# A change to a kernel

A Trainium2 kernel in raw Bass for eight cores. Each change is traced through the code before it is run; then its result is given, and at the end why.

## The inputs

From the reference program:

~~~python
D_MODEL = 1024
BATCH = 16
SEQ = 256
DEPTH = 2
DEC_BATCH = 8
DEC_SEQ = 2048
PAST_LEN = 256
GRID_W = 64
N_CONV_LAYERS = (DEPTH + 1) // 2
N_ATTN_LAYERS = DEPTH // 2
SC_WIDTH = D_MODEL // 2
SC_KERNEL = 3
CF_WIDTH = D_MODEL // 2
CF_KERNEL = 31
GQA_HEADS = 8
GQA_KV_HEADS = 2
GQA_HEAD_DIM = 64
MLA_HEADS = 8
MLA_Q_LORA = 384
MLA_KV_LORA = 256
MLA_NOPE = 64
MLA_ROPE = 32
MLA_V = 64
FFN_HIDDEN = ((8 * D_MODEL // 3 + 255) // 256) * 256
ROPE_THETA = 10000.0
NORM_EPS = 1e-6
Q_BLOCK = 128
N_MOD = 6
CONV_IN = 3 * SC_WIDTH + 2 * CF_WIDTH
CONV_MIX = SC_WIDTH + CF_WIDTH
GQA_Q = GQA_HEADS * GQA_HEAD_DIM
GQA_KV = GQA_KV_HEADS * GQA_HEAD_DIM
ATTN_IN = GQA_Q + 2 * GQA_KV + MLA_Q_LORA + MLA_KV_LORA + MLA_ROPE
ATTN_MIX = GQA_Q + MLA_HEADS * MLA_V
def setup_inputs(seed: int = 0) -> dict:
    key = jax.random.key(seed)
    ks = iter(jax.random.split(key, 40))
    f32 = jnp.float32
    def nrm(shape, scale=1.0):
        return jax.random.normal(next(ks), shape, f32) * scale
    def gain(shape):
        return 1.0 + nrm(shape, 0.05)
    na, nc = N_ATTN_LAYERS, N_CONV_LAYERS
    return {
        "x_prompt": nrm((BATCH, SEQ, D_MODEL)),
        "x_sample": nrm((DEC_BATCH, DEC_SEQ, D_MODEL)),
        "cache_gqa_k": nrm((DEC_BATCH, na, PAST_LEN, GQA_KV_HEADS, GQA_HEAD_DIM)),
        "cache_gqa_v": nrm((DEC_BATCH, na, PAST_LEN, GQA_KV_HEADS, GQA_HEAD_DIM)),
        "cache_mla_ckv": nrm((DEC_BATCH, na, PAST_LEN, MLA_KV_LORA)),
        "cache_mla_krope": nrm((DEC_BATCH, na, PAST_LEN, MLA_ROPE)),
        "c": nrm((DEC_BATCH, D_MODEL)),
        "c_ctx": nrm((D_MODEL,)),
        "ada_w": nrm((DEPTH, D_MODEL, N_MOD * D_MODEL), 0.5 * D_MODEL ** -0.5),
        "ada_b": nrm((DEPTH, N_MOD * D_MODEL), 0.02),
        "norm_pre": gain((DEPTH, 2, D_MODEL)),
        "norm_post": gain((DEPTH, 2, D_MODEL)),
        "conv_w_in": nrm((nc, D_MODEL, CONV_IN), D_MODEL ** -0.5),
        "conv_sc_w": nrm((nc, SC_KERNEL, SC_WIDTH), SC_KERNEL ** -0.5),
        "conv_cf_b_in": nrm((nc, 2 * CF_WIDTH), 0.02),
        "conv_cf_dw_w": nrm((nc, CF_KERNEL, CF_WIDTH), CF_KERNEL ** -0.5),
        "conv_cf_dw_b": nrm((nc, CF_WIDTH), 0.02),
        "conv_cf_ln_g": gain((nc, CF_WIDTH)),
        "conv_cf_ln_b": nrm((nc, CF_WIDTH), 0.02),
        "conv_w_out": nrm((nc, CONV_MIX, D_MODEL), CONV_MIX ** -0.5),
        "conv_b_out": nrm((nc, D_MODEL), 0.02),
        "attn_w_in": nrm((na, D_MODEL, ATTN_IN), D_MODEL ** -0.5),
        "attn_q_norm": gain((na, GQA_HEAD_DIM)),
        "attn_k_norm": gain((na, GQA_HEAD_DIM)),
        "attn_q_a_norm": gain((na, MLA_Q_LORA)),
        "attn_w_q_b": nrm((na, MLA_Q_LORA, MLA_HEADS * (MLA_NOPE + MLA_ROPE)), MLA_Q_LORA ** -0.5),
        "attn_kv_a_norm": gain((na, MLA_KV_LORA)),
        "attn_w_kv_b": nrm((na, MLA_KV_LORA, MLA_HEADS * (MLA_NOPE + MLA_V)), MLA_KV_LORA ** -0.5),
        "attn_w_out": nrm((na, ATTN_MIX, D_MODEL), ATTN_MIX ** -0.5),
        "ffn_w_gate": nrm((DEPTH, D_MODEL, FFN_HIDDEN), D_MODEL ** -0.5),
        "ffn_w_up": nrm((DEPTH, D_MODEL, FFN_HIDDEN), D_MODEL ** -0.5),
        "ffn_w_down": nrm((DEPTH, FFN_HIDDEN, D_MODEL), FFN_HIDDEN ** -0.5),
    }
~~~

## The kernel

This version passes the check below. Parts that the changes do not touch are left out, as marked.

~~~python
import numpy as np
import concourse.bass as bass
import concourse.mybir as mybir
from concourse.bass_utils import run_bass_kernel_spmd
F32 = mybir.dt.float32
BF16 = mybir.dt.bfloat16
AF = mybir.ActivationFunctionType
ALU = mybir.AluOpType
D = 1024
NS = 2048
NP_ = 512
NT = NS + NP_
FF = 2816
NHC = FF // 128
EPS = 1e-6
THETA = 10000.0
NK = 256 + NT
ARENA0 = 16512
ARENA1 = 229344
PADS31 = [15 + 512 * i for i in range(4)] + [2078, 2349]
PADS3 = [1 + 512 * i for i in range(4)] + [2050, 2307]
FFN_GROUPS = [[(0, 0, 512, 0), (512, 512, 512, 0), (2048, 1024, 256, 1)],
              [(1024, 0, 512, 0), (1536, 512, 512, 0), (2304, 1024, 256, 1)]]
ATT_BLOCKS = [(gt, gi, lt, n, v) for gi, g in enumerate(FFN_GROUPS) for (gt, lt, n, v) in g]
LAT_BLOCKS = [b for b in ATT_BLOCKS if b[4] == 0]
CTX_BLOCKS = [b for b in ATT_BLOCKS if b[4] == 1]
CONV_BLOCKS = LAT_BLOCKS + CTX_BLOCKS
SWAP16 = [(i + 16) % 32 for i in range(32)]
SWAP8 = [i + 8 if i % 16 < 8 else i - 8 for i in range(32)]
def _heads():
    for who in ("g", "m"):
        for p in range(4):
            for blk in LAT_BLOCKS[:2] + [None] + LAT_BLOCKS[2:]:
                for hh in range(2):
                    yield who, p, 2 * p + hh, blk
HEADS = list(_heads())
LAT_NO = {b[0]: i for i, b in enumerate(LAT_BLOCKS)}
UNITS = []
# ... lines 39 to 45 left out
LAST_UNIT = {_u[0]: _n for _n, _u in enumerate(UNITS)}
FIRST_UNIT = {_u[0]: _n for _n, _u in reversed(list(enumerate(UNITS)))}
PREP = {}
# ... lines 49 to 52 left out
COLS = {}
NCOL = 0
# ... lines 55 to 59 left out
def _rope_consts():
# ... lines 61 to 64 left out
    for half in (32, 16):
        C = np.zeros((128, NS), np.float64)
        S = np.zeros((128, NS), np.float64)
# ... lines 68 to 77 left out
class Sig:
    def __init__(self, nc, name, marks):
        self.h = nc.alloc_semaphore(name)
        self.name = name
        self.n = 0
        self.known = marks.get(name)
        self.mine = {}
    def inc(self, key, by=1):
        self.n += by
        self.mine[key] = self.n
        return self.h, by
    def at(self, key):
        return self.h, (0 if self.known is None else self.known[key])
class Banks:
    def __init__(self, ids, book, of):
        self.ids = ids
        self.i = 0
        self.book = book
        self.of = of
        self.free = []
    def take(self, key, sig, sig_key, width=1):
        at = self.i % len(self.ids)
        b = self.ids[at]
        self.i += width
        self.free = []
        for k in range(b, b + width):
            if k in self.book and self.book[k] not in self.free:
                self.free.append(self.book[k])
            self.book[k] = (sig, sig_key)
        self.of[key] = b
        return b
class Riders:
    def __init__(self):
        self.queue = ([], [])
        self.live = []
        self.since = [0, 0]
        self.need = [0, 0]
        self.done = [0, 0]
    def push(self, gen, gap, lane=0):
        self.queue[lane].append((gen, gap))
    def tick(self, times=1):
        for _ in range(times):
            for lane in range(2):
                if self.queue[lane] and self.since[lane] >= self.need[lane]:
                    gen, self.need[lane] = self.queue[lane].pop(0)
                    self.live.append((gen, lane))
                    self.since[lane] = 0
                self.since[lane] += 1
            for gen, lane in list(self.live):
                if next(gen, "end") == "end":
                    self.live.remove((gen, lane))
                    self.done[lane] += 1
    def drain(self, upto=None):
        while (self.queue[0] or self.queue[1] or self.live) if upto is None else self.done[0] < upto:
            self.tick()
def idle(ticks):
    for _ in range(ticks):
        yield
def build_pass(marks):
    nc = bass.Bass("TRN2", target_bir_lowering=False)
    def din(name, shape):
        return nc.dram_tensor(name, list(shape), F32, kind="ExternalInput").ap()
    def dout(name, shape):
        return nc.dram_tensor(name, list(shape), F32, kind="ExternalOutput").ap()
# ... lines 142 to 167 left out
    nk_d = dout("nk", [128, NP_])
    nv_d = dout("nv", [128, 4, 128])
    nckv_d = dout("nckv", [128, 2, NP_])
    nkr_d = dout("nkr", [32, NP_])
    x_scr = nc.dram_tensor("x_scr", [3, 128, 8 * NT], F32).ap()
    def x_block(t, gt, n):
        return t[:, 8 * gt:8 * (gt + n)].rearrange("p (c n) -> p c n", c=8)
# ... lines 175 to 177 left out
    def sb(name, shape, dt, at=None):
        n_sb[0] += 1
        n = (int(np.prod(shape[1:])) * size[dt] + 63) // 64 * 64
        o = off[0] if at is None else at
        if at is None:
            off[0] += n
        assert o + n <= ARENA1, (name, o + n)
        return nc.alloc_sbuf_tensor_at("%s_%d" % (name, n_sb[0]), list(shape), dt, offset=o)
# ... lines 186 to 202 left out
    tmpf = [sb("tmpf%d" % i, [128, 512], F32) for i in range(4)]
# ... lines 204 to 207 left out
    krf = sb("krf", [128, 512], F32, at=S0 + 4096)
    P0 = off[0]
    iot = sb("iot", [128, 128], F32, at=P0)
    HB = [sb("HB%d" % i, [128, 8, 1280], BF16, at=P0 + i * 20480) for i in range(2)]
# ... lines 212 to 231 left out
    QM = HB
    o += 2 * 20480
    QG = [sb("QG%d" % i, [128, 4, 1280], BF16, at=o + i * 10240) for i in range(2)]
    rk = [sb("rk%d" % j, [128, 512], F32, at=o + j * 2048) for j in range(4)]
    vout = sb("vout", [128, 4, 128], F32, at=o + 8192)
    kout = sb("kout", [128, NP_], F32, at=o + 10240)
    ckvo = sb("ckvo", [128, 2, NP_], F32, at=o + 12288)
    o += 2 * 10240
    KG = sb("KG", [128, 4, NK], BF16, at=o)
    oKG = [sb("oKG%d" % i, [128, 4, 1280], BF16, at=o + i * 10240) for i in range(2)]; o += 4 * NK * 2
    VG = sb("VG", [128, 22, 192], BF16, at=o)
    wout1 = sb("wout1", [128, 8, D], BF16, at=o - 4 * NK * 2 + 20480); o += 22 * 192 * 2
    ckvT = sb("ckvT", [128, 2, NK], BF16, at=o); o += 2 * NK * 2
    KM = [sb("KM%d" % i, [96, NK], BF16, at=o + i * NK * 2) for i in range(4)]
# ... lines 246 to 256 left out
    nsw = [sb("nsw%d" % i, [128, 512], F32, at=NSW0 + i * 2048) for i in range(2)]
    o = X0
    VM = [sb("VM%d" % i, [128, 22, 192], BF16, at=o + i * 8448) for i in range(2)]; o += 2 * 8448
# ... lines 260 to 265 left out
    def cat1(kc, grp, lt, n):
        return QG[grp][:, kc, lt:lt + n] if kc < 4 else QM[grp][:, 2 * (kc - 4), lt:lt + n]
    def o1(c, grp, lt, n):
        return QM[grp][:, 2 * c + 1, lt:lt + n] if c < 4 else oKG[grp][:, c - 4, lt:lt + n]
    psum = nc.alloc_psum_tensor("psum", [128, 8, 512], F32)
    ps = [psum[:, i, :] for i in range(8)]
    book, of = {}, {}
    bk = Banks(range(6), book, of)
# ... lines 274 to 280 left out
    def cv(name, i=0):
        return colv[:, COLS[name] + i:COLS[name] + i + 1]
    def A_(l, s, c, v):
        return Acoef[:, l, s, c, v:v + 1]
    def B_(l, s, c, v):
        return mod[:, l, 3 * s * 8 + c, v:v + 1]
    def G_(l, s, c, v):
        return Gcoef[:, l, s, c, v:v + 1]
    sigs = []
    def sig(name):
        s = Sig(nc, name, marks)
        sigs.append(s)
        return s
# ... lines 294 to 341 left out
    km = sig("k_projected")
    ks = sig("k_stats_summed")
    ka = sig("k_act")
    kd = sig("k_dve")
# ... lines 346 to 348 left out
    o_st = sig("cache_out_stored")
# ... lines 350 to 355 left out
    qac = sig("q_act")
    qd = sig("q_dve")
# ... lines 358 to 370 left out
    for sub_layer, after in (((0, 0), (0, 1)), ((0, 1), (1, 0)), ((1, 0), (1, 1)), ((1, 1), None)):
# ... lines 372 to 374 left out
    GAP = {}
# ... lines 376 to 385 left out
    N_BEFORE = (6 + 6, 6 + 6 + 6 + 6)
    n_in = len(CONV_BLOCKS)
    def ada_slot(ng):
        return ng if ng < 8 else ng % 4
    def gap(no):
        return GAP[jobs[no][0]]
    def down_steps(l, gi):
        g = FFN_GROUPS[gi]
        if (l, gi) == (1, 1):
            return [(nch, [g[0], g[2]]) for nch in range(8)] + [(nch, [g[1]]) for nch in range(8)]
        return [(nch, g) for nch in range(8)]
    def norm_bank(no):
        if jobs[no][1] == (1, 1) and jobs[no][3][1]:
            return ba
        return bn1 if jobs[no][1] == (0, 0) and jobs[no][3][1] else bn
    def h_key(l, s, gt):
        return {(0, 0): "in", (0, 1): (0, 0), (1, 0): (0, 1), (1, 1): (1, 0)}[l, s], gt
    def out_pair(sub_layer, c, grp, lt, n):
        if sub_layer == (1, 0):
            if c < 4:
                return HB[grp][:, 2 * c + 1:2 * c + 4:2, lt:lt + n]
            return oKG[grp][:, c - 4:c - 2, lt:lt + n]
        return HB[grp][:, c:c + 2, lt:lt + n]
    def out_chunk(sub_layer, c, grp, lt, n):
        return o1(c, grp, lt, n) if sub_layer == (1, 0) else HB[grp][:, c, lt:lt + n]
# ... lines 411 to 415 left out
            def sums(part):
                bank = norm_bank(no)
                b = bank.take((key, part), nrs, (key, part, "ln"))
                for u in bank.free:
                    pe.wait_ge(*u[0].at(u[1]))
                for c in range(0, 8, 2):
                    pe.wait_ge(*nsq[part].at((key, c)))
                    buf = (nsqA, nsqB)[part][sq_i[part] % 4]
                    sq_i[part] += 1
                    for i in range(2):
                        m = pe.matmul(ps[b][:, :n], ones_b[:], buf[:, i, :n], start=(c + i == 0), stop=(c + i == 7))
                    m.then_inc(*nsm.inc((key, part, c)))
# ... lines 428 to 538 left out
        for bi, (gt, grp, lt, n, v) in enumerate(CONV_BLOCKS):
# ... lines 540 to 589 left out
        for bi in range(last + 1):
# ... lines 591 to 630 left out
        for bi, (gt, grp, lt, n, v) in enumerate(ATT_BLOCKS):
# ... lines 632 to 682 left out
        def latent_queries(bi):
            (gt, grp, lt, n, v) = ATT_BLOCKS[bi]
            pe.wait_ge(*qd.at(("qa", gt, 2)))
            if bi == 0:
                pe.wait_ge(*qb_ld.at("all"))
            for p in range(4):
                b = bq.take(("qn", gt, p), *((qac, ("qn", gt, p)) if p < 2 else (qd, ("qn", gt, p))))
                for u in bq.free:
                    pe.wait_ge(*u[0].at(u[1]))
                for kc in range(3):
                    i = pe.matmul(ps[b][:, :n], wqb[:, kc, p * 128:(p + 1) * 128], qab[bi % 2][:, kc, :n],
                                  start=(kc == 0), stop=(kc == 2))
                i.then_inc(*q2.inc(("qn", gt, p)))
            for c in range(2):
                b = bq.take(("qr", gt, c), qac, ("qr", gt, c))
                for u in bq.free:
                    pe.wait_ge(*u[0].at(u[1]))
                for kc in range(3):
                    i = pe.matmul(ps[b][:, :n], wqb[:, kc, 512 + c * 128:512 + (c + 1) * 128], qab[bi % 2][:, kc, :n],
                                  start=(kc == 0), stop=(kc == 2))
                i.then_inc(*q2.inc(("qr", gt, c)))
        pe.wait_ge(*qw_ld.at("all"))
        pe.wait_ge(*nrs.at((h_key(1, 0, 2304), 1, "ln")))
        for bi, (gt, grp, lt, n, v) in enumerate(ATT_BLOCKS):
            h = QM[grp]
            def project(key, w, c):
                for kc in range(8):
                    i = pe.matmul(ps[b][:, :n], w[:, kc, c * 128:(c + 1) * 128], h[:, kc, lt:lt + n], start=(kc == 0), stop=(kc == 7))
                i.then_inc(*qm.inc(key))
            def head_sums(c0):
                b = bq.take(("qst", gt, c0), qac, ("ln", gt, c0), 2)
                for u in bq.free:
                    pe.wait_ge(*u[0].at(u[1]))
                for c in (c0, c0 + 1):
                    pe.wait_ge(*qac.at(("sq", gt, c)))
                    pe.matmul(ps[b + c - c0][:, :n], blk64_b[:], sqb[0][:, c, :n], start=True, stop=True).then_inc(*qs.inc((gt, c)))
# ... lines 719 to 808 left out
    def early_norms(side, norm, last_norm):
        for no in range(len(jobs) - 3, len(jobs) - 1):
            side.push(norm(no), gap(no))
        side.push(last_norm(), 0, 1)
    def first_job(l, gi):
        return N_BEFORE[l] + 3 * gi
    def act_prog(act):
# ... lines 816 to 818 left out
        def squares(no, part, c, src):
            key, n = jobs[no][0], jobs[no][3][3]
            h = hist[part]
            if len(h) >= 4:
                act.wait_ge(*nsm.at(h[-4]))
            act.activation((nsqA, nsqB)[part][len(h) % 4][:, :, :n], src, AF.Square).then_inc(*nsq[part].inc((key, c)))
            h.append((key, part, c))
        def norm(no):
            key, sub_layer, after, (gt, grp, lt, n, v) = jobs[no]
            def rstd(part):
                act.wait_ge(*nsm.at((key, part, 6)))
                if no and jobs[no - 1][1 + part] is not None:
                    act.wait_ge(*(nx, nt)[part].at((jobs[no - 1][0], 7)))
                r = nrsb[part][:, :n]
                act.activation(r, ps[bn.of[(key, part)]][:, :n], AF.Ln, bias=epsc[:, 0:1], scale=1.0 / D).then_inc(*nrs.inc((key, part, "ln")))
                act.wait_ge(*nrs.at((key, part, "ln")))
                act.activation(r, r, AF.Exp, scale=-0.5).then_inc(*nrs.inc((key, part, "exp")))
# ... lines 836 to 934 left out
        for bi, (gt, grp, lt, n, v) in enumerate(CONV_BLOCKS):
# ... lines 936 to 981 left out
        for bi in range(len(CONV_BLOCKS)):
# ... lines 983 to 1005 left out
        for bi, (gt, grp, lt, n, v) in enumerate(ATT_BLOCKS):
# ... lines 1007 to 1041 left out
        def latent_queries(bi):
            (gt, grp, lt, n, v) = ATT_BLOCKS[bi]
            for p in range(2):
                act.wait_ge(*q2.at(("qn", gt, p)))
                for hh in range(2):
                    act.activation(QM[grp][0:64, 2 * p + hh, lt:lt + n], ps[bq.of[("qn", gt, p)]][64 * hh:64 * hh + 64, :n], AF.Copy
                                   ).then_inc(*qac.inc(("qn", gt, p)))
            for c in range(2):
                if bi:
                    act.wait_ge(*qd.at(("rp", ATT_BLOCKS[bi - 1][0], c)))
                    act.wait_ge(*qp.at(("r", ATT_BLOCKS[bi - 1][0], c)))
                act.wait_ge(*q2.at(("qr", gt, c)))
                act.activation(rpf[c][:, :n], ps[bq.of[("qr", gt, c)]][:, :n], AF.Copy).then_inc(*qac.inc(("qr", gt, c)))
        for bi, (gt, grp, lt, n, v) in enumerate(ATT_BLOCKS):
            before = ATT_BLOCKS[bi - 1][0]
            if bi == 0:
                act.wait_ge(*okr_st.at(2304))
                act.wait_ge(*kd.at(("rdone", 2304)))
                act.wait_ge(*kd.at(("cn", 2304, 1)))
                act.wait_ge(*km.at(("v", 2304)))
                act.wait_ge(*x_st[job_no[h_key(1, 0, 2304)] % 2].at(h_key(1, 0, 2304)))
                act.wait_ge(*nt.at((h_key(1, 0, 2304), 7)))
            for c in range(4):
                act.wait_ge(*qm.at(("q", gt, c)))
                if bi:
                    act.wait_ge(*qs.at((before, c)))
                    act.wait_ge(*qd.at(("QG", before, c)))
                    act.wait_ge(*qp.at(("q", before, c)))
                p = ps[bq.of[("q", gt, c)]][:, :n]
                act.activation(sqb[0][:, c, :n], p, AF.Square).then_inc(*qac.inc(("sq", gt, c)))
                act.activation(ntmp[c][:, :n], p, AF.Copy, scale=cv("qn")).then_inc(*qac.inc(("qf", gt, c)))
            def head_rstd(c0):
                act.wait_ge(*qs.at((gt, c0 + 1)))
                b = bq.of[("qst", gt, c0)]
                act.activation(qrs[:, c0:c0 + 2, :n], psum[:, b:b + 2, :n], AF.Ln, bias=epsc[:, 0:1], scale=1.0 / 64
                               ).then_inc(*qac.inc(("ln", gt, c0)))
                act.wait_ge(*qac.at(("ln", gt, c0)))
                act.activation(qrs[:, c0:c0 + 2, :n], qrs[:, c0:c0 + 2, :n], AF.Exp, scale=-0.5).then_inc(*qac.inc(("rs", gt, c0)))
            for c in range(3):
                act.wait_ge(*qm.at(("qa", gt, c)))
# ... lines 1082 to 1084 left out
                p = ps[bq.of[("qa", gt, c)]][:, :n]
                act.activation(sqb[1][:, c, :n], p, AF.Square).then_inc(*qac.inc(("sqa", gt, c)))
                act.activation(qaf[:, c, :n], p, AF.Copy).then_inc(*qac.inc(("qaf", gt, c)))
                if c == 0:
                    head_rstd(0)
# ... lines 1090 to 1093 left out
            act.activation(rsb[0][:, :n], ps[bq.of[("qast", gt)]][:, :n], AF.Ln, bias=epsc[:, 0:1], scale=1.0 / 384
                           ).then_inc(*qac.inc(("lna", gt)))
            act.wait_ge(*qac.at(("lna", gt)))
            act.activation(rsb[0][:, :n], rsb[0][:, :n], AF.Exp, scale=-0.5).then_inc(*qac.inc(("rsa", gt)))
        latent_queries(len(ATT_BLOCKS) - 1)
        act.wait_ge(*qd.at("all"))
        act.wait_ge(*o_st.at("all"))
        for u, (j, kc, (gt, grp, lt, n, v), first, last) in enumerate(UNITS):
            if u >= 4:
# ... lines 1103 to 1112 left out
    def dve_prog(dve):
# ... lines 1114 to 1116 left out
        def post(no, part):
# ... lines 1118 to 1121 left out
            for c in range(8):
# ... lines 1123 to 1126 left out
                dve.scalar_tensor_tensor(t, out_chunk((l, s), c, grp, lt, n), G_(l, s, c, v), nrsb[part][:, :n],
                                         ALU.mult, ALU.mult).then_inc(*ntp.inc((key, c)))
                dve.wait_ge(*ntp.at((key, c)))
                dve.tensor_tensor(x[:, c, :n], x[:, c, :n], t, ALU.add).then_inc(*nx.inc((key, c)))
                if c % 2:
                    yield
        def last_norm():
            yield from idle(20)
            yield from post(len(jobs) - 1, 1)
        def norm(no):
# ... lines 1137 to 1149 left out
            for c in range(8):
# ... lines 1151 to 1154 left out
                dve.scalar_tensor_tensor(t, x[:, c, :n], A_(l, s, c, v), nrsb[1][:, :n],
                                         ALU.mult, ALU.mult).then_inc(*nt.inc((key, c)))
                if c % 2:
                    yield
# ... lines 1159 to 1227 left out
        dve.wait_ge(*iota_ok.at(0))
        dve.tensor_scalar(ident_b[:], iot[:], 0.0, None, ALU.is_equal).then_inc(*const_ok.inc("all"))
        for ci in range(4):
            dve.memset(zpad[ci][:], 0.0).then_inc(*pad0.inc("z"))
        dve.wait_ge(*c_ld.at("all"))
        dve.wait_ge(*const_ok.at("all"))
        def taps(ci):
            for j in range(31):
                dve.tensor_scalar((dg, dgo)[ci % 2][:, j, :], ident_b[:], cv("dww", j * 4 + ci), None, ALU.mult
                                  ).then_inc(*dgs.inc(("dw", ci)))
# ... lines 1238 to 1240 left out
        dve.wait_ge(*pad0.at("z"))
        dve.wait_ge(*const_ok.at("all"))
        for no in range(n_in):
            side.push(norm(no), gap(no))
        last = len(CONV_BLOCKS) - 1
        for bi, (gt, grp, lt, n, v) in enumerate(CONV_BLOCKS):
            side.drain(bi + 1)
            for ci in range(4):
                side.tick()
                dve.wait_ge(*cact.at(("s", ci, bi)))
                dve.scalar_tensor_tensor(zpad[ci][:, PADS31[bi]:PADS31[bi] + n], ps[bk.of[("a", ci, bi)]][:, :n], cv("cfbin", ci),
                                         tmpf[ci][:, :n], ALU.add, ALU.mult).then_inc(*zg.inc((ci, bi)))
                side.tick()
            if bi == 0:
# ... lines 1255 to 1259 left out
        for ci in range(4):
# ... lines 1261 to 1266 left out
            elif ci == 2:
                for j in range(12):
                    dve.tensor_scalar(dg[:, j, :], ident_b[:], cv("scw", j % 3 * 4 + j // 3), None, ALU.mult).then_inc(*dgs.inc(("sc", j // 3)))
        side.drain()
        dve.wait_ge(*dwm.at((3, last)))
        dve.memset(ppad[:], 0.0).then_inc(*pad0.inc("p"))
        dve.wait_ge(*pad0.at("p"))
        def layer_norm(bi):
            (gt, grp, lt, n, v) = CONV_BLOCKS[bi]
            yield from idle(3)
            dve.wait_ge(*lna.at(("m", bi)))
            dve.tensor_tensor(nrsb[1][:, :n], rsb[0][:, :n], rsb[0][:, :n], ALU.mult).then_inc(*lnv.inc(("mm", bi)))
            yield
            dve.wait_ge(*lnv.at(("mm", bi)))
# ... lines 1281 to 1292 left out
            for ci in range(4):
                dve.wait_ge(*lnv.at(("sub", bi, ci)))
                dve.tensor_tensor(ntmp[ci][:, :n], ntmp[ci][:, :n], rsb[1][:, :n], ALU.mult).then_inc(*lnv.inc(("mul", bi, ci)))
            yield
            yield
        for bi in range(last + 1):
            side.push(layer_norm(bi), 4)
        for ci in range(4):
            if ci:
                dve.wait_ge(*scm.at((ci - 1, last)))
            for k in range(last + 3):
                if k <= last:
                    n = CONV_BLOCKS[k][3]
                    dve.wait_ge(*cin.at(("xa", ci, k)))
                    dve.wait_ge(*cact.at(("gc", ci, k)))
                    dve.tensor_tensor(ppad[:, PADS3[k]:PADS3[k] + n], ps[bk.of[("xa", ci, k)]][:, :n], tmpf[k % 2][:, :n],
                                      ALU.mult).then_inc(*pw.inc((ci, k)))
                if k >= 2:
                    bi = k - 2
                    (gt, grp, lt, n, v) = CONV_BLOCKS[bi]
                    dve.wait_ge(*scm.at((ci, bi)))
                    dve.wait_ge(*cact.at(("gb", ci, bi)))
                    dve.tensor_tensor(cat0[:, ci, gt:gt + n], ps[bk.of[("sc", ci, bi)]][:, :n], tmpf[2 + bi % 2][:, :n],
                                      ALU.mult).then_inc(*yaw.inc((ci, bi)))
                side.tick()
        side.drain()
        dve.wait_ge(*cin.at(("gb", 3, last)))
        wout(0, "cbout")
        ffn(0)
        for bi, (gt, grp, lt, n, v) in enumerate(ATT_BLOCKS):
            if bi == 3:
                side.drain()
            k0 = 256 + gt
            c0 = gt - NS
            side.tick(10)
            dve.wait_ge(*ka.at(("kf", gt)))
            if v == 0:
                dve.stream_shuffle(tmpf[1][:, :n], tmpf[0][:, :n], SWAP16).then_inc(*kd.inc(("ksh", gt)))
                dve.wait_ge(*rk_ld.at(gt))
                dve.wait_ge(*kd.at(("ksh", gt)))
                dve.tensor_tensor(tmpf[1][:, :n], tmpf[1][:, :n], rk[1][:, :n], ALU.mult).then_inc(*kd.inc(("kb", gt)))
                dve.wait_ge(*kp.at(("k", gt)))
                dve.wait_ge(*kd.at(("kb", gt)))
                dve.tensor_tensor(tmpf[1][:, :n], tmpf[1][:, :n], tmpf[2][:, :n], ALU.add).then_inc(*kd.inc(("kc", gt)))
                dve.wait_ge(*ka.at(("krf", gt)))
                dve.stream_shuffle(tmpf[3][64:96, :n], krf[64:96, :n], SWAP8).then_inc(*kd.inc(("rsh", gt)))
                dve.wait_ge(*kd.at(("rsh", gt)))
                dve.tensor_tensor(tmpf[3][64:96, :n], tmpf[3][64:96, :n], rk[3][64:96, :n], ALU.mult).then_inc(*kd.inc(("rb", gt)))
                dve.wait_ge(*kp.at(("r", gt)))
                dve.wait_ge(*kd.at(("rb", gt)))
                dve.tensor_tensor(KM[0][64:96, k0:k0 + n], tmpf[3][64:96, :n], krf[64:96, :n], ALU.add).then_inc(*kd.inc(("rdone", gt)))
                dve.wait_ge(*ka.at(("krs", gt)))
                dve.wait_ge(*kd.at(("kc", gt)))
                for g in range(2):
                    r0 = 64 * g
                    dve.tensor_tensor(KG[r0:r0 + 64, 3 * g, k0:k0 + n], tmpf[1][r0:r0 + 64, :n], rsb[0][r0:r0 + 64, :n], ALU.mult
                                      ).then_inc(*kd.inc(("kdone", gt)))
            else:
                dve.wait_ge(*ka.at(("krf", gt)))
                dve.tensor_copy(KM[0][64:96, k0:k0 + n], krf[64:96, c0:c0 + n]).then_inc(*kd.inc(("rdone", gt)))
                dve.wait_ge(*ka.at(("krs", gt)))
                dve.tensor_tensor(kout[:, c0:c0 + n], tmpf[0][:, :n], rsb[0][:, :n], ALU.mult).then_inc(*kd.inc(("ko", gt)))
                dve.wait_ge(*kd.at(("ko", gt)))
                for g in range(2):
                    r0 = 64 * g
                    dve.tensor_copy(KG[r0:r0 + 64, 3 * g, k0:k0 + n], kout[r0:r0 + 64, c0:c0 + n]).then_inc(*kd.inc(("kdone", gt)))
            dve.wait_ge(*ka.at(("crs", gt)))
            for cc in range(2):
                p = ps[bk.of[("c", gt, cc)]][:, :n]
                if v == 0:
                    dve.scalar_tensor_tensor(ckvT[:, cc, k0:k0 + n], p, cv("kvan", cc), rsb[1][:, :n], ALU.mult, ALU.mult
                                             ).then_inc(*kd.inc(("cn", gt, cc)))
                else:
                    dve.scalar_tensor_tensor(ckvo[:, cc, c0:c0 + n], p, cv("kvan", cc), rsb[1][:, :n], ALU.mult, ALU.mult
                                             ).then_inc(*kd.inc(("cn", gt, cc)))
                    dve.wait_ge(*kd.at(("cn", gt, cc)))
                    dve.tensor_copy(ckvT[:, cc, k0:k0 + n], ckvo[:, cc, c0:c0 + n]).then_inc(*kd.inc(("co", gt, cc)))
            dve.wait_ge(*km.at(("v", gt)))
            nv = n // 128
            pv = ps[bk.of[("v", gt)]][:, 0:n].rearrange("p (t g d) -> p t g d", t=nv, g=2)
            if v:
                dve.tensor_copy(vout[:, c0 // 128:c0 // 128 + nv, :].rearrange("p t (g d) -> p t g d", g=2), pv).then_inc(*kd.inc(("vo", gt)))
            for g in range(2):
                dve.tensor_copy(VG[:, k0 // 128:k0 // 128 + nv, 128 * g:128 * g + 64], pv[:, :, g, :]).then_inc(*kd.inc(("v", gt)))
            side.tick(4)
        def latent_queries(bi):
            (gt, grp, lt, n, v) = ATT_BLOCKS[bi]
            for p in range(2, 4):
                dve.wait_ge(*q2.at(("qn", gt, p)))
                for hh in range(2):
                    dve.tensor_copy(QM[grp][0:64, 2 * p + hh, lt:lt + n], ps[bq.of[("qn", gt, p)]][64 * hh:64 * hh + 64, :n]
                                    ).then_inc(*qd.inc(("qn", gt, p)))
            for c in range(2):
                dve.wait_ge(*qac.at(("qr", gt, c)))
                if bi:
                    dve.wait_ge(*qrow.at(ATT_BLOCKS[bi - 1][0]))
                if v == 0:
                    dve.stream_shuffle(nrsb[c][:, :n], rpf[c][:, :n], SWAP8).then_inc(*qd.inc(("rsh", gt, c)))
                    dve.wait_ge(*qd.at(("rsh", gt, c)))
                    dve.tensor_tensor(nrsb[c][:, :n], nrsb[c][:, :n], rq[LAT_NO[gt] % 2][3][:, :n], ALU.mult).then_inc(*qd.inc(("rb", gt, c)))
                    dve.wait_ge(*qp.at(("r", gt, c)))
                    dve.wait_ge(*qd.at(("rb", gt, c)))
                    dve.tensor_tensor(rpb[:, c, :n], rpf[c][:, :n], nrsb[c][:, :n], ALU.add).then_inc(*qd.inc(("rp", gt, c)))
                else:
                    dve.tensor_copy(rpb[:, c, :n], rpf[c][:, :n]).then_inc(*qd.inc(("rp", gt, c)))
        for bi, (gt, grp, lt, n, v) in enumerate(ATT_BLOCKS):
            for c in range(4):
                dve.wait_ge(*qac.at(("qf", gt, c)))
                if v == 0:
                    t = nsw[c % 2]
                    dve.stream_shuffle(t[:, :n], ntmp[c][:, :n], SWAP16).then_inc(*qd.inc(("sh", gt, c)))
                    dve.wait_ge(*rq_ld[LAT_NO[gt] % 2].at(gt))
                    dve.wait_ge(*qd.at(("sh", gt, c)))
                    dve.tensor_tensor(t[:, :n], t[:, :n], rq[LAT_NO[gt] % 2][1][:, :n], ALU.mult).then_inc(*qd.inc(("b", gt, c)))
                    dve.wait_ge(*qp.at(("q", gt, c)))
                    dve.wait_ge(*qd.at(("b", gt, c)))
                    dve.tensor_tensor(t[:, :n], ntmp[c][:, :n], t[:, :n], ALU.add).then_inc(*qd.inc(("c", gt, c)))
                    dve.wait_ge(*qac.at(("rs", gt, c // 2 * 2)))
                    dve.wait_ge(*qd.at(("c", gt, c)))
                    dve.tensor_tensor(QG[grp][:, c, lt:lt + n], t[:, :n], qrs[:, c, :n], ALU.mult).then_inc(*qd.inc(("QG", gt, c)))
                else:
                    dve.wait_ge(*qac.at(("rs", gt, c // 2 * 2)))
                    dve.tensor_tensor(QG[grp][:, c, lt:lt + n], ntmp[c][:, :n], qrs[:, c, :n], ALU.mult).then_inc(*qd.inc(("QG", gt, c)))
            if bi:
                latent_queries(bi - 1)
            dve.wait_ge(*qac.at(("rsa", gt)))
            for c in range(3):
                if bi >= 2:
                    dve.wait_ge(*q2.at(("qr", ATT_BLOCKS[bi - 2][0], 1)))
                dve.scalar_tensor_tensor(qab[bi % 2][:, c, :n], qaf[:, c, :n], cv("qan", c), rsb[0][:, :n], ALU.mult, ALU.mult
                                         ).then_inc(*qd.inc(("qa", gt, c)))
        latent_queries(len(ATT_BLOCKS) - 1)
        dve.wait_ge(*qd.at(("rp", 2304, 1)))
        dve.tensor_copy(epsc[:], epsc[:]).then_inc(*qd.inc("all"))
        def invert(j):
            who, p, h, blk = HEADS[j]
            lrow = 0 if (h // 4 if who == "g" else h % 2) else 64
            dve.wait_ge(*pvm.at(LAST_UNIT[j]))
            if j >= 2:
                dve.wait_ge(*ctw.at(j - 2))
            o = 64 * (h % 2)
            dve.reciprocal(ntmp[j % 2][o:o + 64, :], ps[bv.of[("O", j)]][lrow:lrow + 64, :]).then_inc(*rcp.inc(j))
        def write(j):
            who, p, h, blk = HEADS[j]
            orow = 64 if (h // 4 if who == "g" else h % 2) else 0
            o = 64 * (h % 2)
            dve.wait_ge(*rcp.at(j))
            if who == "g" and h % 2 == 0:
                dve.wait_ge(*sm.at(LAST_UNIT[j + 1]))
            for (gt, grp, lt, n, v), c0 in ([(blk, 0)] if blk is not None else [(CTX_BLOCKS[0], 0), (CTX_BLOCKS[1], 256)]):
                dve.tensor_tensor(cat1(p + (4 if who == "m" else 0), grp, lt, n)[o:o + 64, :], ps[bv.of[("O", j)]][orow:orow + 64, c0:c0 + n],
                                  ntmp[j % 2][o:o + 64, c0:c0 + n], ALU.mult).then_inc(*ctw.inc(j))
        def latent_kv(p, step):
            if step == 0 and p >= 2:
# ... lines 1447 to 1449 left out
            if step < 6:
                c0, cn = step * 512, min(512, NK - step * 512)
                for hh in range(2):
                    dve.tensor_copy(KM[p % 2 * 2 + hh][0:64, c0:c0 + cn], b[64 * hh:64 * hh + 64, :cn]).then_inc(*prd.inc((p, step)))
            else:
                t0 = 4 * (step - 6)
# ... lines 1456 to 1474 left out
    def pool_prog(pool):
        last_q = []
        def rope_rows(pool, bi):
            (gt, grp, lt, n, v) = ATT_BLOCKS[bi]
            for c in range(2):
                if v == 0:
                    pool.wait_ge(*qac.at(("qr", gt, c)))
                    pool.wait_ge(*qd.at(("rsh", gt, c)))
                    pool.wait_ge(*qp.at(last_q[-1]))
                    pool.tensor_tensor(rpf[c][:, :n], rpf[c][:, :n], rq[LAT_NO[gt] % 2][2][:, :n], ALU.mult).then_inc(*qp.inc(("r", gt, c)))
                    last_q.append(("r", gt, c))
                else:
                    qp.mine[("r", gt, c)] = qp.n
# ... lines 1488 to 1490 left out
        def ada0(ng):
            if ng >= 8:
                pool.wait_ge(*ada_mm.at((0, ng - 4 if ng >= 12 else ng - 8)))
            pool.dma_start(out=awb0[ada_slot(ng)][:], in_=ada_w_d[0, ng]).then_inc(*aw_ld[ada_slot(ng)].inc(ng, 16))
# ... lines 1495 to 1550 left out
        pool.dma_start(out=wkr[:], in_=wkr_d).then_inc(*kw_ld.inc("r", 16))
        pool.dma_start(out=wv[:], in_=wv_d).then_inc(*kw_ld.inc("all", 16))
        pool.wait_ge(*dnm.at((0, 7, 2304)))
        pool.dma_start(out=wckv[:], in_=wckv_d).then_inc(*cw_ld.inc("all", 16))
        pool.memset(KG[64:128, 0, :], 0.0).then_inc(*vm1.inc("z0"))
        pool.memset(KG[64:128, 2, :], 0.0).then_inc(*vm1.inc("z2"))
        pool.memset(KG[0:64, 1, :], 0.0).then_inc(*vm1.inc("z1"))
        pool.memset(KG[0:64, 3, :], 0.0).then_inc(*vm1.inc("z3"))
        pool.wait_ge(*vm1.at("z3"))
        pool.memset(VG[:, :, 64:128], 1.0).then_inc(*vm1.inc("VG"))
        for g in range(2):
            for par in range(2):
                r0 = 64 * par
                pool.dma_start(out=KG[r0:r0 + 64, 2 * g + par, 0:256], in_=ckT_d[r0:r0 + 64, g, :]).then_inc(*cst_ld.inc("k", 16))
            pool.dma_start(out=VG[:, 0:2, 128 * g:128 * g + 64], in_=cv_d[:, :, g, :]).then_inc(*cst_ld.inc("v", 16))
        pool.dma_start(out=ckvT[:, :, 0:256], in_=cckvT_d).then_inc(*cst_ld.inc("c", 16))
        pool.dma_start(out=KM[0][64:96, 0:256], in_=ckrT_d).then_inc(*cst_ld.inc("all", 16))
        pool.dma_start(out=wq[:], in_=wq_d).then_inc(*qw_ld.inc("q", 16))
        pool.dma_start(out=wqa[:], in_=wqa_d).then_inc(*qw_ld.inc("all", 16))
        for bi, (gt, grp, lt, n, v) in enumerate(ATT_BLOCKS):
            k0 = 256 + gt
            if v == 0:
                pool.wait_ge(*vm1.at("VG"))
                if bi:
                    pool.wait_ge(*kp.at(("r", LAT_BLOCKS[LAT_NO[gt] - 1][0])))
                pool.wait_ge(*rk_ld.at(gt))
                pool.wait_ge(*ka.at(("kf", gt)))
                pool.tensor_tensor(tmpf[2][:, :n], tmpf[0][:, :n], rk[0][:, :n], ALU.mult).then_inc(*kp.inc(("k", gt)))
                pool.wait_ge(*ka.at(("krf", gt)))
                pool.wait_ge(*kd.at(("rsh", gt)))
                pool.wait_ge(*kp.at(("k", gt)))
                pool.tensor_tensor(krf[64:96, :n], krf[64:96, :n], rk[2][64:96, :n], ALU.mult).then_inc(*kp.inc(("r", gt)))
            pool.wait_ge(*kd.at(("kdone", gt)))
            pool.dma_start(out=KG[64:128, 1, k0:k0 + n], in_=KG[0:64, 0, k0:k0 + n]).then_inc(*kdup.inc((gt, 0), 16))
            pool.dma_start(out=KG[0:64, 2, k0:k0 + n], in_=KG[64:128, 3, k0:k0 + n]).then_inc(*kdup.inc("all", 16))
        pool.wait_ge(*km.at(("v", 2304)))
        pool.wait_ge(*nt.at((h_key(1, 0, 2304), 7)))
        pool.dma_start(out=wqb[:], in_=wqb_d).then_inc(*qb_ld.inc("b", 16))
        pool.dma_start(out=wkvb[:], in_=wkvb_d).then_inc(*qb_ld.inc("all", 16))
        for bi, (gt, grp, lt, n, v) in enumerate(ATT_BLOCKS):
            if v == 0:
                pool.wait_ge(*rq_ld[LAT_NO[gt] % 2].at(gt))
                for c in range(4):
                    pool.wait_ge(*qac.at(("qf", gt, c)))
                    pool.wait_ge(*qd.at(("sh", gt, c)))
                    pool.wait_ge(*(qp.at(last_q[-1]) if last_q else kp.at(("r", 1536))))
                    pool.tensor_tensor(ntmp[c][:, :n], ntmp[c][:, :n], rq[LAT_NO[gt] % 2][0][:, :n], ALU.mult).then_inc(*qp.inc(("q", gt, c)))
                    last_q.append(("q", gt, c))
            else:
# ... lines 1600 to 1606 left out
        for i in range(1, 4):
            pool.dma_start(out=KM[i][64:96, :], in_=KM[0][64:96, :]).then_inc(*krow.inc("rope", 16))
        pool.wait_ge(*qd.at("all"))
        pool.wait_ge(*q2.at(("qr", 2304, 1)))
        pool.wait_ge(*qp.at(last_q[-1]))
# ... lines 1612 to 1619 left out
    def sp_prog(sp):
        sp.dma_start(out=colv[:], in_=cols_d).then_inc(*c_ld.inc("all", 16))
        def load(no):
            key, sub_layer, after, (gt, grp, lt, n, v) = jobs[no]
# ... lines 1624 to 1634 left out
        def store(no):
            key, sub_layer, after, (gt, grp, lt, n, v) = jobs[no]
            dst = y_d if after is None else x_scr[2 * sub_layer[0] + sub_layer[1]]
            if no == len(jobs) - 1:
                for c in (0, 4):
                    sp.wait_ge(*nx.at((key, c + 3)))
                    sp.dma_start(out=x_block(dst, gt, n)[:, c:c + 4, :], in_=xblk[no % 2][:, c:c + 4, :n]
                                 ).then_inc(*x_st[no % 2].inc(key, 16))
                return
            sp.wait_ge(*nx.at((key, 7)))
            sp.dma_start(out=x_block(dst, gt, n), in_=xblk[no % 2][:, :, :n]).then_inc(*x_st[no % 2].inc(key, 16))
        def rope_k(gt):
            if gt == 0:
                sp.wait_ge(*dnm.at((0, 7, 2304)))
            else:
                before = LAT_BLOCKS[LAT_NO[gt] - 1][0]
                sp.wait_ge(*kd.at(("rdone", before)))
                sp.wait_ge(*kp.at(("r", before)))
                sp.wait_ge(*rk_ld.at(before))
            for j, src in enumerate((C64_d, S64_d, C32_d, S32_d)):
                sp.dma_start(out=rk[j][:], in_=src[:, gt:gt + 512]).then_inc(*rk_ld.inc(gt, 16))
        def rope_q(gt):
            i = LAT_NO[gt]
            if i >= 2:
                before = LAT_BLOCKS[i - 2][0]
                sp.wait_ge(*qd.at(("rp", before, 1)))
                sp.wait_ge(*rq_ld[i % 2].at(before))
            for j, src in enumerate((C64_d, S64_d, C32_d, S32_d)):
                sp.dma_start(out=rq[i % 2][j][:], in_=src[:, gt:gt + 512]).then_inc(*rq_ld[i % 2].inc(gt, 16))
        def rope_out(gt, n):
            c0 = gt - NS
            sp.wait_ge(*ka.at(("krf", gt)))
            sp.dma_start(out=nkr_d[:, c0:c0 + n], in_=krf[64:96, c0:c0 + n]).then_inc(*okr_st.inc(gt, 16))
        last_pp = n_in + 12
        for no in range(last_pp - 1):
            if no >= 2 and jobs[no - 2][1] is not None:
                store(no - 2)
            load(no)
        rope_k(0)
        rope_k(512)
        store(last_pp - 3)
        load(last_pp - 1)
        store(last_pp - 2)
        rope_k(1024)
        store(last_pp - 1)
        rope_out(2048, 256)
        rope_k(1536)
        rope_out(2304, 256)
        for gt, cn in ((2048, 0), (2304, 256)):
            sp.wait_ge(*kd.at(("v", gt)))
        sp.dma_start(out=nk_d, in_=kout[:]).then_inc(*o_st.inc("k", 16))
        sp.dma_start(out=nckv_d, in_=ckvo[:]).then_inc(*o_st.inc("c", 16))
        sp.dma_start(out=nv_d, in_=vout[:]).then_inc(*o_st.inc("all", 16))
        for no in (last_pp - 2, last_pp - 1):
            sp.wait_ge(*nt.at((jobs[no][0], 7)))
            sp.wait_ge(*x_st[no % 2].at(jobs[no][0]))
        for i in range(2):
            rope_q(LAT_BLOCKS[i][0])
        for bi, (gt, grp, lt, n, v) in enumerate(ATT_BLOCKS):
            sp.wait_ge(*qd.at(("rp", gt, 1)))
            sp.wait_ge(*qm.at(("qa", gt, 2)))
            for h in range(8):
                sp.dma_start(out=QM[grp][64:96, h, lt:lt + n], in_=rpb[32 * (h % 4):32 * (h % 4) + 32, h // 4, :n]
                             ).then_inc(*qrow.inc(gt, 16))
            if v == 0 and LAT_NO[gt] + 2 < 4:
                rope_q(LAT_BLOCKS[LAT_NO[gt] + 2][0])
        sp.wait_ge(*pvm.at(len(UNITS) - 1))
        for no in range(last_pp, len(jobs) + 2):
            if no >= last_pp + 2:
                store(no - 2)
            if no < len(jobs):
                load(no)
        for i in range(2):
            sp.wait_ge(x_st[i].h, max(x_st[i].n, 1))
    with nc.Block() as block:
        block.tensor(pe_prog)
        block.scalar(act_prog)
        block.vector(dve_prog)
        block.gpsimd(pool_prog)
        block.sync(sp_prog)
    return nc, {s.name: s.mine for s in sigs}
def build_nc():
    _, marks = build_pass({})
    nc, again = build_pass(marks)
    assert marks == again
    return nc
_NC_CACHE = {}
def kernel(x_prompt, x_sample, cache_gqa_k, cache_gqa_v, cache_mla_ckv, cache_mla_krope, c, c_ctx,
# ... lines 1723 to 1733 left out
    def kmajor(w):
        w = f(w)
        return g(w.reshape(w.shape[0] // 128, 128, w.shape[1]).transpose(1, 0, 2))
# ... lines 1737 to 1785 left out
    R = res.results
# ... lines 1787 to 1791 left out
    nv = [np.asarray(R[i]["nv"]).transpose(1, 0, 2).reshape(NP_, 128) for i in range(8)]
# ... lines 1793 to 1800 left out
~~~

## The check

Each version is built for the chip and then run in the instruction-level simulator with its race detector on. The run must end, and the outputs must be finite and agree with the reference within bounds. A version can fail by a data race, a semaphore race, a deadlock, NaN or inf, wrong values, a read of memory that it has not written, or a refusal by the build. The simulator fills memory that was never written with NaN and refuses most reads of bytes that still belong to an earlier tile.

## Change 1, to the kernel above

~~~diff
--- before.py
+++ after.py
@@ -1325,19 +1325,27 @@
             k0 = 256 + gt
             c0 = gt - NS
             side.tick(10)
-            dve.wait_ge(*ka.at(("kf", gt)))
             if v == 0:
+                dve.wait_ge(*ka.at(("krf", gt)))
+                dve.stream_shuffle(tmpf[3][64:96, :n], krf[64:96, :n], SWAP8).then_inc(*kd.inc(("rsh", gt)))
+                dve.wait_ge(*ka.at(("kf", gt)))
                 dve.stream_shuffle(tmpf[1][:, :n], tmpf[0][:, :n], SWAP16).then_inc(*kd.inc(("ksh", gt)))
                 dve.wait_ge(*rk_ld.at(gt))
+                dve.wait_ge(*kd.at(("rsh", gt)))
+                dve.tensor_tensor(tmpf[3][64:96, :n], tmpf[3][64:96, :n], rk[3][64:96, :n], ALU.mult).then_inc(*kd.inc(("rb", gt)))
                 dve.wait_ge(*kd.at(("ksh", gt)))
                 dve.tensor_tensor(tmpf[1][:, :n], tmpf[1][:, :n], rk[1][:, :n], ALU.mult).then_inc(*kd.inc(("kb", gt)))
+            dve.wait_ge(*km.at(("v", gt)))
+            nv = n // 128
+            pv = ps[bk.of[("v", gt)]][:, 0:n].rearrange("p (t g d) -> p t g d", t=nv, g=2)
+            if v:
+                dve.tensor_copy(vout[:, c0 // 128:c0 // 128 + nv, :].rearrange("p t (g d) -> p t g d", g=2), pv).then_inc(*kd.inc(("vo", gt)))
+            for g in range(2):
+                dve.tensor_copy(VG[:, k0 // 128:k0 // 128 + nv, 128 * g:128 * g + 64], pv[:, :, g, :]).then_inc(*kd.inc(("v", gt)))
+            if v == 0:
                 dve.wait_ge(*kp.at(("k", gt)))
                 dve.wait_ge(*kd.at(("kb", gt)))
                 dve.tensor_tensor(tmpf[1][:, :n], tmpf[1][:, :n], tmpf[2][:, :n], ALU.add).then_inc(*kd.inc(("kc", gt)))
-                dve.wait_ge(*ka.at(("krf", gt)))
-                dve.stream_shuffle(tmpf[3][64:96, :n], krf[64:96, :n], SWAP8).then_inc(*kd.inc(("rsh", gt)))
-                dve.wait_ge(*kd.at(("rsh", gt)))
-                dve.tensor_tensor(tmpf[3][64:96, :n], tmpf[3][64:96, :n], rk[3][64:96, :n], ALU.mult).then_inc(*kd.inc(("rb", gt)))
                 dve.wait_ge(*kp.at(("r", gt)))
                 dve.wait_ge(*kd.at(("rb", gt)))
                 dve.tensor_tensor(KM[0][64:96, k0:k0 + n], tmpf[3][64:96, :n], krf[64:96, :n], ALU.add).then_inc(*kd.inc(("rdone", gt)))
@@ -1367,13 +1375,6 @@
                                              ).then_inc(*kd.inc(("cn", gt, cc)))
                     dve.wait_ge(*kd.at(("cn", gt, cc)))
                     dve.tensor_copy(ckvT[:, cc, k0:k0 + n], ckvo[:, cc, c0:c0 + n]).then_inc(*kd.inc(("co", gt, cc)))
-            dve.wait_ge(*km.at(("v", gt)))
-            nv = n // 128
-            pv = ps[bk.of[("v", gt)]][:, 0:n].rearrange("p (t g d) -> p t g d", t=nv, g=2)
-            if v:
-                dve.tensor_copy(vout[:, c0 // 128:c0 // 128 + nv, :].rearrange("p t (g d) -> p t g d", g=2), pv).then_inc(*kd.inc(("vo", gt)))
-            for g in range(2):
-                dve.tensor_copy(VG[:, k0 // 128:k0 // 128 + nv, 128 * g:128 * g + 64], pv[:, :, g, :]).then_inc(*kd.inc(("v", gt)))
             side.tick(4)
         def latent_queries(bi):
             (gt, grp, lt, n, v) = ATT_BLOCKS[bi]
@@ -1396,21 +1397,27 @@
                 else:
                     dve.tensor_copy(rpb[:, c, :n], rpf[c][:, :n]).then_inc(*qd.inc(("rp", gt, c)))
         for bi, (gt, grp, lt, n, v) in enumerate(ATT_BLOCKS):
-            for c in range(4):
-                dve.wait_ge(*qac.at(("qf", gt, c)))
-                if v == 0:
-                    t = nsw[c % 2]
+            for k in range(5):
+                if k < 4 and v == 0:
+                    c, t = k, nsw[k % 2]
+                    dve.wait_ge(*qac.at(("qf", gt, c)))
+                    if c >= 2:
+                        dve.wait_ge(*qd.at(("QG", gt, c - 2)))
                     dve.stream_shuffle(t[:, :n], ntmp[c][:, :n], SWAP16).then_inc(*qd.inc(("sh", gt, c)))
                     dve.wait_ge(*rq_ld[LAT_NO[gt] % 2].at(gt))
                     dve.wait_ge(*qd.at(("sh", gt, c)))
                     dve.tensor_tensor(t[:, :n], t[:, :n], rq[LAT_NO[gt] % 2][1][:, :n], ALU.mult).then_inc(*qd.inc(("b", gt, c)))
+                if k and v == 0:
+                    c, t = k - 1, nsw[(k - 1) % 2]
                     dve.wait_ge(*qp.at(("q", gt, c)))
                     dve.wait_ge(*qd.at(("b", gt, c)))
                     dve.tensor_tensor(t[:, :n], ntmp[c][:, :n], t[:, :n], ALU.add).then_inc(*qd.inc(("c", gt, c)))
                     dve.wait_ge(*qac.at(("rs", gt, c // 2 * 2)))
                     dve.wait_ge(*qd.at(("c", gt, c)))
                     dve.tensor_tensor(QG[grp][:, c, lt:lt + n], t[:, :n], qrs[:, c, :n], ALU.mult).then_inc(*qd.inc(("QG", gt, c)))
-                else:
+                if k and v:
+                    c = k - 1
+                    dve.wait_ge(*qac.at(("qf", gt, c)))
                     dve.wait_ge(*qac.at(("rs", gt, c // 2 * 2)))
                     dve.tensor_tensor(QG[grp][:, c, lt:lt + n], ntmp[c][:, :n], qrs[:, c, :n], ALU.mult).then_inc(*qd.inc(("QG", gt, c)))
             if bi:
@@ -1678,18 +1685,18 @@
         rope_k(1024)
         store(last_pp - 1)
         rope_out(2048, 256)
-        rope_k(1536)
-        rope_out(2304, 256)
-        for gt, cn in ((2048, 0), (2304, 256)):
-            sp.wait_ge(*kd.at(("v", gt)))
-        sp.dma_start(out=nk_d, in_=kout[:]).then_inc(*o_st.inc("k", 16))
-        sp.dma_start(out=nckv_d, in_=ckvo[:]).then_inc(*o_st.inc("c", 16))
-        sp.dma_start(out=nv_d, in_=vout[:]).then_inc(*o_st.inc("all", 16))
         for no in (last_pp - 2, last_pp - 1):
             sp.wait_ge(*nt.at((jobs[no][0], 7)))
             sp.wait_ge(*x_st[no % 2].at(jobs[no][0]))
         for i in range(2):
             rope_q(LAT_BLOCKS[i][0])
+        rope_k(1536)
+        rope_out(2304, 256)
+        for gt, cn in ((2048, 0), (2304, 256)):
+            sp.wait_ge(*kd.at(("co", gt, 1)))
+        sp.dma_start(out=nk_d, in_=kout[:]).then_inc(*o_st.inc("k", 16))
+        sp.dma_start(out=nckv_d, in_=ckvo[:]).then_inc(*o_st.inc("c", 16))
+        sp.dma_start(out=nv_d, in_=vout[:]).then_inc(*o_st.inc("all", 16))
         for bi, (gt, grp, lt, n, v) in enumerate(ATT_BLOCKS):
             sp.wait_ge(*qd.at(("rp", gt, 1)))
             sp.wait_ge(*qm.at(("qa", gt, 2)))
~~~

### Trace

1. Hunks, in order.
 - DVE K loop, top: the wait on `ka ("kf", gt)` moves inside `v == 0`. `rsh` and `rb` (`tmpf[3][64:96]`, `krf`, `rk[3]`) move ahead of `kc`. The V copies (`vout`, `VG`, the PSUM bank of `("v", gt)`) move ahead of `kc`, `rdone`, `kdone` and `cn`.
 - DVE K loop, bottom: the old V copies and their wait on `km ("v", gt)` leave.
 - DVE Q loop: `c in range(4)` becomes five pipelined trips over `nsw[0..1]`, `ntmp[c]`, `qrs`, `QG`.
 - SP: the last two `nt`/`x_st` waits and two `rope_q` calls move ahead of `rope_k(1536)`, `rope_out(2304)` and the output stores. The store wait changes from `kd ("v", gt)` to `kd ("co", gt, 1)`.

2. Semaphore marks. Moving increments changes the `kd` and `qd` numbers. `build_pass({})` records them and the second pass supplies them through `self.known[key]`. Every key in the new waits is still incremented: `("co", gt, 1)` by each context block and `("QG", gt, c - 2)` by each latent block. DVE is the printed incrementer of `kd` and `qd`, in one program order. Stale counts close at `assert marks == again`.

3. Rope chain of K, gt = 0. The new order is `rsh`, `ksh`, `rb`, `kb`, V, `kc`, `rdone`.
 - `rsh` reads `krf` after `ka ("krf", gt)`. Pool overwrites `krf` only after `kd.at(("rsh", gt))`.
 - `rb` reads `rk[3]`, and `rk_ld.at(gt)` is still waited before it. `rb` also waits on `kd ("rsh", gt)`, and the add still waits on `kd ("rb", gt)`.
 - `kb` waits on `ksh`, and `kc` waits on `kp ("k", gt)` and `kb`.
 - Can Pool's `k` need a DVE result that now comes later? It waits on `vm1`, `rk_ld`, `kf`, and for later trips the previous latent `r`; none is a later DVE step of this block. Its `r` needs `rsh`, now earlier. No cycle there.

4. Reuse of `rk`, `tmpf`, `krf`. For gt = 512, `rope_k` waits on `kd ("rdone", 0)` and `kp ("r", 0)`. All `rk[1]` and `rk[3]` reads by DVE precede `rdone` in its program. Pool writes `tmpf[2]` after `kdone` of the earlier block, which follows `kc`. `tmpf[1]` and `tmpf[3]` are rewritten by the engine that last read them, and `rdone`/`kdone` carry waits between. At gt = 1024, after context block 2048, `krf` columns 0 to 255 are still being stored by `rope_out(2048)`. That store stays ahead of the moved SP waits, so its issue is not delayed. ACT's wait before rewriting `krf` is in left-out lines.

5. Removed `kf` wait for context blocks. `kout` still reads `tmpf[0]`. The remaining waits on ACT are `krf` and `krs`, on the same semaphore `ka`. The `krs` value is the result of square, head sum and Exp. The ACT lines 1007-1041 are left out, so whether `kf` precedes `krs` is not printed. If it does, the larger count covers it, since the Trainium skill's PSUM page makes ScalarE's queue strict FIFO and engine updates fire on completion. Nothing printed contradicts that order; a small residue remains.

6. V moved earlier: can DVE block for ever at `km ("v", gt)`? PE's V projection would have to need `kc`, `rdone`, `kdone` or `cn` of the same block. The PE lines 632-682 are left out. `bk = Banks(range(6), ...)` makes single-width reuse come six takes later, so a bank waiting on this block's `cn` would need six takes after that `c` and before V. The DVE side shows only the K/rope, two `c` and V products, with statistics on ACT, so this is unlikely. Side work is unchanged in kind: `side.tick(10)` and `side.tick(4)` remain outside the whole region, so a norm rider needed by PE before V had to run before the old V wait too. No printed cycle.

7. V destinations. At gt = 0, `VG[:, 2:6, 0:64]` and `128:192` are written before DVE waits on `kp ("k", 0)`, which formerly implied Pool's memsets. Does the memset collide? It covers columns 64:128, disjoint from both copies. The cache DMA writes tiles 0:2, while the first copy starts at tile 256 // 128 = 2. Does the region still hold FFN data? DVE waits on `rk_ld.at(0)`, and SP issued those loads after `dnm.at((0, 7, 2304))`; that wait still precedes V. For 2304 the copy covers tiles 20 and 21 of 22. `vout` slots are 0:2 and 2:4.

8. Lost implications of `kd ("v", gt)`. It used to imply `cn`, `co` and `kdone`. SP now waits on `("co", gt, 1)`, which follows `ko`, `vo`, `v` and both `ckvo` writes, so all three stored buffers are complete. Other readers in left-out PE lines are not visible; the later attention reads follow DVE Q results, which follow all the K work in DVE program order.

9. Q loop by hand, gt = 0.
 - k = 0: shuffle and `b` for c = 0 in `nsw[0]`.
 - k = 1: the same for c = 1 in `nsw[1]`, then `c` and `QG` for c = 0.
 - k = 2: wait `("QG", gt, 0)`, already issued at k = 1; c = 2 rewrites `nsw[0]`; then c = 1 finishes.
 - k = 3: wait `("QG", gt, 1)`, issued at k = 2; c = 3 rewrites `nsw[1]`; then c = 2 finishes.
 - k = 4: c = 3 finishes.

 Is `t` mismatched? `nsw[(k - 1) % 2]` gives 0, 1, 0, 1 for c = 0..3, matching the shuffles. No extra wait names an increment still ahead.

10. Q across engines. Pool's `q` for c waits on `qf`, `sh` for c and its own last op; it needs no `QG`. ACT makes `qf` for all four c before needing anything of this block from DVE; its `qd` waits name `before`. So waiting for `qf` c + 1 before finishing c makes no cycle. `head_rstd(2)` lies near left-out lines, but `rs` was waited on before too, and the new trips finish c = 1 before requiring it.
 - Next block: ACT waits on `qd ("QG", before, c)` before `qf`, and the first shuffle into `nsw[0]` and `nsw[1]` follows the last readers through DVE's own waits on `qd`.
 - Context: k = 1..4 gives c = 0..3 with `qf` and `rs` waited. The count is four.

11. SP move: a cycle? SP now holds `rope_k(1536)` until `nt` of the last two norms. `ATT_BLOCKS` runs 0, 512, 2048, 1024, 1536, 2304. DVE does `side.drain()` at `bi == 3`, before 1024; its loads for 0, 512 and 1024 are issued earlier on SP. So the norms complete before 1536 is needed at bi = 4. `store(last_pp - 1)` also precedes its `x_st` wait. `rope_q` for the first two blocks has no further wait since `i >= 2` is false. `rope_out(2304)` still comes before ACT's `okr_st.at(2304)` needs it. No cycle appears.

12. SP move: bytes under `rq`. These loads now land during the K blocks. The definition of `rq` is left out. The waits kept with them, `nt` and `x_st` for both parities, protect the two `xblk` buffers: DVE's last read and the store out. Formerly `kd ("v", 2304)` also preceded them. If `rq` overlapped any K-phase buffer, this would race; no printed line places it there. `rk`, `kout`, `vout` and `ckvo` are at other printed offsets, in the `QG` area. Later reuse waits on `rp` of the block two earlier, unchanged.

13. Weighing. No fault is certain on printed lines. The riskiest new access is the earlier DMA into `rq`, covered as far as printed by `sp.wait_ge(*x_st[no % 2].at(jobs[no][0]))` with its `nt` wait; its placement is the residue, then PE's order for V. The forecast is a pass, with a data race as the main alternative.

Verdict before the run: it passes the check (chance of passing: 80 in 100).

### Result

The version failed with a data race.

~~~text
RaceCondition: Single-core race (core 0)
WRITE(QG0_78_120) without proper synchronization with prior op READ(vout_84_126) that updates cache_out_stored to 48, but this WRITE only waited on cache_out_stored >= 0. The prior op is SDMA packets on HWDGE queue of SP (qSPDynamicHW) engines 0,1,2,3,4,5,6,7,8,9,10,11,12,13,14,15 (#59 on engine 0).
Prior Instruction I-26325 :  SP DMACopy out=[dt.float32@nv_set:[[512, 128], [1, 512]]] in=[dt.float32@vout_84_126_set:[[512, 128], [1, 512]]] queue=qSPDynamicHW mode=Copy oob_is_err=True cce_op=AluOpType.bypass single_packet=False ant_dge_precooked=True  update:S[cache_out_stored]+=16
Current Instruction I-23824 : DVE TensorTensor out=[dt.bfloat16@QG0_78_120_set+3840:[[5120, 128], [1, 512]]] in=[dt.float32@nsw1_107_149_set:[[512, 128], [1, 512]], dt.float32@qrs_30_72_set+1536:[[2048, 128], [1, 512]]] op=AluOpType.mult  update:S[q_dve]++1
~~~

## Trying a fix

The message sets DVE's QG write against the `vout` store on SP, which brings `cache_out_stored` to 48; DVE had waited for 0. Element offset 3840 is 3 * 1280, so this is c = 3 of `QG[0]`, bytes 7680 to 8703 for 512 columns; `vout` begins at byte 8192. DVE never waited on `o_st`. Formerly the `rq` loads followed the stores on the same SP rings, where a later packet's write comes after an earlier packet's read, so `rq_ld` covered the stores. Moving `rope_q` ahead of them removed that order. `kout` and `ckvo` lie likewise under `QG[1]`. The first QG write must follow all three stores: a DVE wait for `o_st.at("all")` keeps the early loads, and covers both halves, whereas moving `rope_q` back would undo them.

~~~diff
--- before.py
+++ after.py
@@ -1410,4 +1410,6 @@
                 if k and v == 0:
                     c, t = k - 1, nsw[(k - 1) % 2]
+                    if bi == 0 and k == 1:
+                        dve.wait_ge(*o_st.at("all"))
                     dve.wait_ge(*qp.at(("q", gt, c)))
                     dve.wait_ge(*qd.at(("b", gt, c)))
~~~

The three stores add 16 each, so 48 means that every read has finished, and all later QG writes follow in DVE order. No cycle appears: SP's stores need K work that DVE has finished, and the ACT step `krf`, which precedes this point. No increment moves, so the counts stay. The remaining risk is a second lost order through `kd ("v", gt)` or the `rq` placement in left-out lines; it is small beside the exact match of bytes. Chance of passing: 85 in 100.

The patched version passed the check.

The run confirms that waiting for the three stores ends this race and uncovers no other; the patched version was not run on a chip. "The first QG write must follow all three stores" is false: in the first block only c = 3 meets `vout`, and `kout` and `ckvo` lie under `QG[1]`. So the cure over-orders, giving up overlap of c = 0 to 2 with the stores. The wait could stand before c = 3.

## Why change 1 failed

The rule is the Trainium skill's, on its DMA page: when a later descriptor of one engine's queue completes, earlier ones have finished reading. Before the change, DVE's wait `dve.wait_ge(*rq_ld[LAT_NO[gt] % 2].at(gt))` therefore protected the stored bytes, though it names only the loads. A chip could store query bytes into `nv`, because nothing orders the two; not run there.

The trace in hindsight. Step 12 went wrong. It wrote that "`rk`, `kout`, `vout` and `ckvo` are at other printed offsets, in the `QG` area", so it held the alias, yet it asked only what the early `rq` loads might overwrite. It did not ask which later writes land on the buffers still being stored.

For the three stored buffers, step 8 checked only that they are filled before their stores. Steps 9 and 10 checked `nsw`, `ntmp` and the semaphores of the `QG` write, not the old tenant of its destination. Step 13 then ranked other residues as the riskiest.

The printed `at=o + 8192` against `at=o + i * 10240` shows the overlap. The SP hunk shows `rope_q` passing ahead of the stores. In the printed lines of the failing version only ACT waits for `o_st`, after its query loop; the patched version gives DVE that wait.

To carry over. When a change moves DMA loads ahead of stores on one queue, check whether a wait on those loads was also what kept later writers off the stores' source bytes, including tiles allocated at the same address under another name.
